# A change to a kernel

A Trainium2 kernel in Tile. Each change is traced through the code before it is run; then its result is given, and at the end why.

## The inputs

From the reference program:

~~~python
D_MODEL = 1024
BATCH = 1
SEQ = 1024
DEPTH = 1
CHUNK = 64
EPS = 1e-6
SSM_WIDTH = 512
SSM_GROUP = 16
SSM_GROUPS = SSM_WIDTH // SSM_GROUP
SSM_STATE = 64
DT_MIN = 1e-3
DT_MAX = 1e-1
ATT_HEADS = 8
HEAD_DIM = 128
ATT_WIDTH = ATT_HEADS * HEAD_DIM
Q_BLOCK = 128
N_BRANCHES = 2
IN_SPLITS = (
    SSM_WIDTH,
    SSM_WIDTH + ATT_WIDTH,
    SSM_WIDTH + 2 * ATT_WIDTH,
    SSM_WIDTH + 3 * ATT_WIDTH,
    SSM_WIDTH + 3 * ATT_WIDTH + ATT_HEADS,
    SSM_WIDTH + 3 * ATT_WIDTH + ATT_HEADS + D_MODEL,
)
IN_COLS = SSM_WIDTH + 3 * ATT_WIDTH + ATT_HEADS + N_BRANCHES * D_MODEL
PEER_HEADS = 8
PEER_KEYS = 128
PEER_EXPERTS = PEER_KEYS * PEER_KEYS
PEER_QUERY = 256
PEER_HALF = PEER_QUERY // 2
PEER_TOPK = 16
TOKEN_BLOCK = 128
kernel_name = "hybrid_s5_fox_peer_block"
~~~

The reference program's inputs, by name, type and shape:

~~~text
x: float32 [1, 1024, 1024]
mix_norm_g: float32 [1, 1024]
w_in: float32 [1, 1024, 5640]
ssm_a_re: float32 [1, 32, 64]
ssm_a_im: float32 [1, 32, 64]
ssm_log_step: float32 [1, 32]
ssm_b_re: float32 [1, 32, 64, 16]
ssm_b_im: float32 [1, 32, 64, 16]
ssm_c_re: float32 [1, 32, 16, 64]
ssm_c_im: float32 [1, 32, 16, 64]
ssm_d: float32 [1, 512]
ssm_w_glu: float32 [1, 512, 2048]
fox_forget_bias: float32 [1, 8]
q_norm_g: float32 [1, 128]
k_norm_g: float32 [1, 128]
w_out: float32 [1, 1024, 1024]
ffn_norm_g: float32 [1, 1024]
peer_w_query: float32 [1, 1024, 2048]
peer_sub_keys: float32 [1, 8, 2, 128, 128]
peer_u: float32 [1, 16384, 1024]
peer_v: float32 [1, 16384, 1024]
~~~

## The kernel

This version passes the check below. Parts that the changes do not touch are left out, as marked.

~~~python
import math
from contextlib import ExitStack, contextmanager
import concourse.bass as bass
import concourse.tile as tile
from concourse import mybir
from concourse._compat import with_exitstack
import concourse._compat as _compat
def _warn_once_fixed(msg, *args, **kwargs):
    kwargs.pop("level", None)
    pass
_compat.warn_once_per_call_stack = _warn_once_fixed
_compat.log.warn_once_per_call_stack = _warn_once_fixed
try:
    import concourse.bass as _b
    _b.log.warn_once_per_call_stack = _warn_once_fixed
except Exception:
    pass
FT = mybir.dt.float32
FR = mybir.dt.float32r
BF = mybir.dt.bfloat16
I32 = mybir.dt.int32
U32 = mybir.dt.uint32
AF = mybir.ActivationFunctionType
OP = mybir.AluOpType
AX = mybir.AxisListType.X
DVE, PE = mybir.EngineType.DVE, mybir.EngineType.PE
S = 1024
D = 1024
P = 128
GROUPS = ((0, 512), (512, 512))
DENSE = (1, 2, 3, 4, 5)
GATHERED = (0, 6, 7)
H = 8
L = 8
CH = 16
EPS = 1e-6
BESIDE = {"first": (0, 0), "att": (3, 1), "score": (0, 1), "resp": (3, 2),
          "branch": (4, 3), "glu": (1, 3), "out": (3, 4), "norm": (1, 2), "mix": (0, 0)}
SETUP, SCAN = 2, 3
PUMP_ACT, PUMP_ROW = 1.0, 5.1
BATCH = 32
NCAND = 60
PASSES = ((0, 0), (0, 1), (1, 0))
def passes(n, late=0):
    first = [z for z in PASSES if not z[late]]
    return [(k, *z) for k in range(n) for z in first] + [(k, *z) for k in range(n) for z in PASSES if z[late]]
@with_exitstack
def kernel_body(ctx: ExitStack, tc: tile.TileContext, x, w_in, w_f, w_query, w_out, w_glu,
# ... lines 49 to 51 left out
    const = ctx.enter_context(tc.tile_pool(name="const", bufs=1))
    dram = ctx.enter_context(tc.tile_pool(name="dram", bufs=1, space=bass.MemoryType.DRAM))
    psum = ctx.enter_context(tc.tile_pool(name="psum", bufs=1, space=bass.MemoryType.PSUM))
    def mm_bank(shape, dtype=FT):
        return psum.tile(shape, dtype, name="mm", bufs=2)
    def tp_bank(shape, dtype=FT):
        return psum.tile(shape, dtype, name="tp", bufs=2)
    idf = const.tile([P, P], FT)
    idb = const.tile([P, P], BF)
    later = const.tile([P, P], BF)
    with tc.tile_pool(name="setup", bufs=1) as sp:
        jp = sp.tile([P, P], I32)
        nc.gpsimd.iota(jp, pattern=[[1, P]], base=0, channel_multiplier=-1)
        nc.vector.tensor_scalar(idf, jp, 0.0, None, op0=OP.is_equal)
        nc.vector.tensor_copy(idb, idf)
        nc.vector.tensor_scalar(later, jp, 0.0, -1e30, op0=OP.is_gt, op1=OP.mult)
    none = const.tile([4, P], BF)
    nc.vector.memset(none, 0.0)
    iota = const.tile([P, P], FT)
    nc.gpsimd.iota(iota, pattern=[[1, P]], base=0, channel_multiplier=0,
                   allow_small_or_imprecise_dtypes=True)
    iotb = const.tile([P, 16], BF)
    nc.vector.tensor_copy(iotb, iota[:, :16])
    def row_bcast(pool, name, src, n, parts=P):
        t = pool.tile([parts, n], FT, name=name)
        nc.sync.dma_start(t, bass.AP(tensor=src.tensor, offset=src.offset, ap=[[0, parts], [1, n]]))
        return t
    qg = const.tile([P, 1], FT)
    kg = const.tile([P, 1], FT)
    fb = const.tile([H, 1], FT)
    def load_constants():
        for t, src in ((qg, q_g), (kg, k_g), (fb, f_bias)):
            nc.sync.dma_start(t, src)
        nc.vector.tensor_scalar(qg, qg, float(P) ** -0.5, None, op0=OP.mult)
    cum_end = const.tile([H, 1], FT)
    nc.vector.memset(cum_end, 0.0)
    s_carry = const.tile([P, 2, 16], FT)
    nc.vector.memset(s_carry, 0.0)
    d_u = dram.tile([S, 512], FT, name="d_u")
    d_ck = dram.tile([H, 4, S], FT, name="d_ck")
    d_cq = dram.tile([H, 4, S], FT, name="d_cq")
    d_k = [dram.tile([P, 2, S], FT, name=f"d_k{h}") for h in range(H)]
    d_v = [dram.tile([P, S // P, 2, P], FT, name=f"d_v{h}") for h in range(H)]
    d_m = [dram.tile([P, H, n], FT, name=f"d_m{g}") for g, (_, n) in enumerate(GROUPS)]
    d_sm = dram.tile([P, 32, 256], FT, name="d_sm")
    d_t = [dram.tile([P, H, n], FT, name=f"d_t{g}") for g, (_, n) in enumerate(GROUPS)]
    d_s2 = dram.tile([P, 4, 8, P], FT, name="d_s2")
    d_uT = [dram.tile([P, 16, 2, n // L], FT, name=f"d_uT{g}") for g, (_, n) in enumerate(GROUPS)]
    d_X = [dram.tile([P, 2, n // L, 16], FT, name=f"d_X{g}") for g, (_, n) in enumerate(GROUPS)]
    d_sw = dram.tile([P, 16, 2, P], FT, name="d_sw")
    d_sc = [dram.tile([2, P, 16, P], FT, name=f"d_sc{n}") for n in range(2)]
    d_bb = dram.tile([2, P, 16, CH], FT, name="d_bb")
    d_x = [dram.tile([P, D], FT, name=f"d_x{b}") for b in range(S // P)]
    d_h = [dram.tile([P, D], FT, name=f"d_h{b}") for b in range(S // P)]
    N1 = DENSE[0] * P
    d_hT = dram.tile([P, 8, 2, GROUPS[0][1] - N1], FT, name="d_hT")
    d_s = [dram.tile([P, 2, H, 2, 16], FT, name=f"d_s{b}") for b in range(S // P)]
    @contextmanager
    def in_order(engine):
        traced = nc.cur_bb.bb.instructions
        n = len(traced)
        yield
        traced = nc.cur_bb.bb.instructions
        behind = next((i for i in reversed(traced[:n]) if i.engine == engine), None)
        for i in traced[n:]:
            if i.engine == engine:
                if behind is not None:
                    tc.add_manual_dep(i, behind.name, mybir.DependencyInfo(
                        mybir.DependencyClass.NoSync, mybir.DependencyReason.DATA), reason="in_order")
                behind = i
    def rsqrt(pool, out_, m):
        t = pool.tile(list(m.shape), FT, name="rsq_t", bufs=2)
        nc.vector.tensor_scalar(out_.bitcast(I32), m.bitcast(I32), -0.5, 1597463007.0,
                                op0=OP.mult, op1=OP.add)
        for _ in range(3):
            nc.vector.scalar_tensor_tensor(t, out_, -0.5, out_, op0=OP.mult, op1=OP.mult)
            nc.vector.tensor_mul(t, t, m)
            nc.vector.scalar_tensor_tensor(out_, t, 1.5, out_, op0=OP.add, op1=OP.mult)
    def top16(v, best, at):
        for k in range(0, 16, 8):
            nc.vector.max(best[:, k:k + 8], v)
            nc.vector.max_index(at[:, k:k + 8], best[:, k:k + 8], v)
            if k == 0:
                nc.vector.match_replace(v, best[:, 0:8], v, -3.0e38)
    def transposed(dst, src):
        for half in range(2):
            pt = tp_bank([P, 4, P])
            for i in range(4):
                c = half * 4 + i
                nc.tensor.transpose(pt[:, i, :], src[:, c * P:(c + 1) * P], idf)
            hi = dst[:, half * 4:half * 4 + 4, 0, :]
            nc.scalar.activation(hi, pt, AF.Copy)
            nc.vector.tensor_sub(dst[:, half * 4:half * 4 + 4, 1, :], pt, hi)
    def stacked(dst, src, halves=slice(0, 2), groups=slice(0, 16)):
        for j, gh in enumerate(range(2)[halves]):
            for i in range(2):
                nc.sync.dma_start(dst[i * 64:(i + 1) * 64, j], src[i, gh * 64:(gh + 1) * 64, groups])
    def s5_setup():
        G2 = 16
        with tc.tile_pool(name="s5set", bufs=1, side="right") as sp:
            def load(name, src, shape):
                t = sp.tile(shape, FT, name=name)
                nc.sync.dma_start(t, src)
                return t
# ... lines 156 to 162 left out
            def small(name):
                return sp.tile([P, G2], FT, name=name)
            def ts(o, i, a, b=None, op0=OP.mult, op1=OP.add):
                if b is None:
                    nc.vector.tensor_scalar(o, i, a, None, op0=op0)
                else:
                    nc.vector.tensor_scalar(o, i, a, b, op0=op0, op1=op1)
            def stt(o, a, s, b, op0, op1):
                nc.vector.scalar_tensor_tensor(o, a, s, b, op0=op0, op1=op1)
            MAGIC = 12582912.0
            en, er, eq = small("en"), small("er"), small("eq")
            ei = sp.tile([P, G2], I32, name="ei")
# ... lines 175 to 230 left out
            lp = sp.tile([P, 2, 9, G2], FT, name="lp")
# ... lines 232 to 272 left out
            bbr, bbi = sp.tile(big, FT, name="bbr"), sp.tile(big, FT, name="bbi")
            tb = sp.tile(big, FT, name="tb")
# ... lines 275 to 282 left out
            def lam(part, lo, n):
                v = lp[:, part, lo:lo + n, :].rearrange("p n g -> p g n")
                return v[:, :, :, None].to_broadcast([P, G2, n, CH])
            def over(v, n):
                return v[:, :, None, :].to_broadcast([P, G2, n, CH])
            cor = sp.tile([P, G2, 9, CH], FT, name="cor")
            coi = sp.tile([P, G2, 9, CH], FT, name="coi")
            tc9 = sp.tile([P, G2, 9, CH], FT, name="tc9")
# ... lines 291 to 302 left out
            win = sp.tile([P, 2, G2, 8, CH], FT, name="win")
# ... lines 304 to 314 left out
            for g0 in range(0, G2, 2):
# ... lines 316 to 320 left out
                wt = sp.tile([P, 2, 2, P], FT, name="wt", bufs=2)
# ... lines 322 to 324 left out
            bb = sp.tile([P, 2, G2, CH], FT, name="bb")
            stacked(bb, d_bb)
            rep = sp.tile([P, 2, G2, 8, CH], FT, name="win")
            for gh in range(2):
                nc.vector.tensor_copy(rep[:, gh], over(bb[:, gh], 8))
            for g0 in range(0, 32, 4):
                gh, gg = divmod(g0, 16)
                co = sp.tile([P, 1, 4, P], FT, name="co", bufs=2)
# ... lines 333 to 337 left out
                kz = sp.tile([P, 4, 256], FT, name="kz", bufs=2)
# ... lines 339 to 348 left out
    lam_re = const.tile([P, 8, 2, 16], FT)
    lam_im = const.tile([P, 8, 2, 16], FT)
# ... lines 351 to 353 left out
    left = [0.0, 0.0]
    def pump(n, m=0):
        for i, (work, k) in enumerate(((pending, n), (gating, m))):
            left[i] += k
            while left[i] >= 1 and work:
                left[i] -= 1
                if next(work[0], True):
                    work.pop(0)
            if not work:
                left[i] = 0.0
    def front(g):
        t0, GT = GROUPS[g]
        NB, NC, B0 = GT // P, GT // L, t0 // P
        last_group = g + 1 == len(GROUPS)
        def hl_tile():
            return fe.tile([P, 8, 2, GT], FR, name="hT")
        def inverse_root(pool, o, m):
            nc.vector.tensor_scalar(m, m, 1.0 / D, EPS, op0=OP.mult, op1=OP.add)
            rsqrt(pool, o, m)
        def unit(src, part, kk=8):
            pump(*BESIDE[part])
            if g == 0 and part == "att":
                for _ in range(SETUP):
                    next(setup, None)
            parts = []
            for k0 in range(0, kk, 4):
                ws = fe.tile([P, 4, 2, 256], FR, name="ws", bufs=4)
                if g == 0:
                    raw = wp.tile([P, 4, 256], FT, name="wraw", bufs=2)
                    nc.sync.dma_start(raw, src[:, k0:k0 + 4, :])
                    nc.scalar.activation(ws[:, :, 0, :], raw, AF.Copy)
                    nc.vector.tensor_sub(ws[:, :, 1, :], raw, ws[:, :, 0, :])
                    kept = dram.tile([P, 4, 2, 256], FT, name=f"d_w{len(split)}")
                    nc.sync.dma_start(kept, ws.bitcast(FT))
                    split.append(kept)
                else:
                    nc.sync.dma_start(ws.bitcast(FT), split.pop(0))
                parts.append(ws)
            return parts
        def by_token(o, act, w, b, late=1):
            for n, (k, i, j) in enumerate(passes(8, late)):
                nc.tensor.matmul(o, act[:, k, i, b * P:(b + 1) * P], w[k // 4][:, k % 4, j, :],
                                 start=(n == 0), stop=(n == 23))
        def by_column(o, act, w, c, kk=8):
            for n, (k, i, j) in enumerate(passes(kk)):
                nc.tensor.matmul(o, w[k // 4][:, k % 4, i, c * P:(c + 1) * P], act[:, k, j, :],
                                 start=(n == 0), stop=(n == 3 * kk - 1))
        hT = hl_tile()
        with tc.tile_pool(name=f"nrm{g}", bufs=1, side="right", reuse_waits="tile") as sp:
            xs = []
            ms = sp.tile([P, NB], FT, name="ms")
            rs = sp.tile([P, NB], FT, name="rs")
            for b in range(NB):
                xb = sp.tile([P, D], FT, name="xb", bufs=NB)
                nc.sync.dma_start(xb, x[t0 + b * P:t0 + (b + 1) * P, :])
                sq = sp.tile([P, D], FT, name="sq", bufs=NB)
# ... lines 410 to 414 left out
            for b in range(NB):
                inverse_root(sp, rs[:, b:b + 1], ms[:, b:b + 1])
                hb = sp.tile([P, D], FT, name="sq", bufs=NB)
                nc.vector.scalar_tensor_tensor(hb, xs[b], rs[:, b:b + 1], gmix, op0=OP.mult, op1=OP.mult)
                transposed(hT[:, :, :, b * P:(b + 1) * P], hb)
        yield
        with tc.tile_pool(name=f"fg{g}", bufs=1, side="left", reuse_waits="tile") as sp:
            wf = sp.tile([P, 8, H], FT, name="wf")
            nc.sync.dma_start(wf, w_f)
            wfs = sp.tile([P, 8, 2, H], FR, name="wfs")
# ... lines 425 to 432 left out
            lg = sp.tile([H, GT], FT, name="lg")
            nc.vector.tensor_scalar(lg, pf, fb, None, op0=OP.add)
            ab = sp.tile([H, GT], FT, name="ab")
# ... lines 436 to 439 left out
            ones = sp.tile([H, GT], FT, name="ones")
            nc.vector.memset(ones, 1.0)
            cum = sp.tile([H, GT], FT, name="cum")
            nc.vector.tensor_tensor_scan(cum, ones, lg, cum_end, op0=OP.mult, op1=OP.add)
            nc.vector.tensor_copy(cum_end, cum[:, GT - 1:GT])
            rows = sp.tile([H, 5, GT], FR, name="rows")
# ... lines 446 to 454 left out
        with tc.tile_pool(name=f"upr{g}", bufs=1, side="right", reuse_waits="tile") as sp:
            for c in range(2):
                w = unit(w_in[c], "first")
                for b in range(NB):
                    pp = mm_bank([P, 256])
                    by_token(pp, hT, w, b)
                    ut = sp.tile([P, 256], FT, name="ut", bufs=2)
                    nc.scalar.activation(ut, pp, AF.Copy)
                    nc.sync.dma_start(d_u[t0 + b * P:t0 + (b + 1) * P, c * 256:(c + 1) * 256], ut)
        HC = 2 * NC
        def load_chunks(pool):
            uc = pool.tile([HC, L, 256], FT, name="uc")
            for e in range(2):
                nc.sync.dma_start(uc[e * NC:(e + 1) * NC], d_u[t0:t0 + GT, e * 256:(e + 1) * 256]
                                  .rearrange("(c t) n -> c t n", t=L))
            return uc
        def scan():
            with tc.tile_pool(name=f"scan{g}", bufs=1, side="right", reuse_waits="tile") as ip:
                uc = load_chunks(ip)
                up = ip.tile([HC, 16, L, CH], FT, name="up")
                uT = ip.tile([P, 16, 2, NC], FT, name="uT")
                swt = []
                for k0 in range(0, 16, 8):
                    sw = ip.tile([P, 8, 2, P], FT, name="sw", bufs=2)
                    nc.sync.dma_start(sw, d_sw[:, k0:k0 + 8])
                    swt.append(sw)
                X = ip.tile([P, 2, NC + 1, 16], FT, name="X")
                nc.vector.tensor_copy(up, uc.rearrange("c t (q h) -> c q t h", q=16))
                for q0 in range(0, 16, 4):
                    pt = tp_bank([P, 4, 2, NC])
                    for q in range(4):
                        nc.tensor.transpose(pt[:, q].rearrange("p e c -> p (e c)"),
                                            up[:, q0 + q].rearrange("c t h -> c (t h)"), idf[:HC, :HC])
                    nc.scalar.activation(uT[:, q0:q0 + 4], pt, AF.Copy)
                nc.sync.dma_start(d_uT[g], uT)
                nc.vector.tensor_copy(X[:, :, 0], s_carry)
                for g0 in range(0, 16, 2):
                    pt = psum.tile([P, 2, 2, NC], FT, name="S", bufs=2)
                    for gg in range(2):
                        e, k = divmod(g0 + gg, 8)
                        for gh in range(2):
                            for i in range(2):
                                nc.tensor.matmul(pt[gh * 64:gh * 64 + 64, gg, i, :],
                                                 swt[e][:, k, i, gh * 64:gh * 64 + 64],
                                                 uT[:, 2 * k + gh, e, :], start=True, stop=True)
                    nc.scalar.activation(X[:, :, 1:, g0:g0 + 2].rearrange("p i c g -> p g i c"), pt, AF.Copy)
                shape = [P, 8, 2, 16]
                def advance(to, re, im, state, swapped):
                    t1 = ip.tile(shape, FT, name="t1", bufs=2)
                    t2 = ip.tile(shape, FT, name="t2", bufs=2)
                    nc.vector.tensor_mul(t1, re, state)
                    nc.vector.tensor_mul(t2, im, swapped)
                    nc.vector.tensor_add(to, to, t1)
                    nc.vector.tensor_add(to, to, t2)
                one_re = lam_re[:, 0:1].to_broadcast(shape)
                one_im = lam_im[:, 0:1].to_broadcast(shape)
                runs = X[:, :, 1:].rearrange("p i (s j) g -> p s j i g", s=8)
                for j in range(1, NC // 8):
                    advance(runs[:, :, j], one_re, one_im, runs[:, :, j - 1], runs[:, :, j - 1, ::-1, :])
                for s0 in range(0, NC, 8):
                    s = X[:, :, s0:s0 + 1].rearrange("p i s g -> p s i g")
                    advance(X[:, :, s0 + 1:s0 + 9].rearrange("p i s g -> p s i g"), lam_re, lam_im,
                            s.to_broadcast(shape), s[:, :, ::-1, :].to_broadcast(shape))
                nc.vector.tensor_copy(s_carry, X[:, :, NC])
                nc.sync.dma_start(d_X[g], X[:, :, :NC])
        if g:
            scan()
            yield
        ap_ctx = ExitStack()
        sp = ap_ctx.enter_context(tc.tile_pool(name=f"att{g}", bufs=1, side="left", reuse_waits="tile"))
        pj = apart[0] if g else sp
        for hp in range(4):
# ... lines 527 to 530 left out
            raws = []
            ss = pj.tile([P, 2, NB, 2], FT, name="ss", bufs=2)
            rs = pj.tile([P, 2, NB, 2], FT, name="rs", bufs=2)
            for qk in range(2):
                w = unit(w_in[2 + 4 * qk + hp], "att")
                raw = pj.tile([P, NB, 2, P], FT, name="qkraw", bufs=2)
                for b in range(NB):
# ... lines 538 to 540 left out
                    for h in range(2):
                        sq = pj.tile([P, P], FT, name="sq")
# ... lines 543 to 547 left out
            for qk, gv in ((0, qg), (1, kg)):
                raw = raws[qk]
                nc.vector.tensor_mul(raw, raw, rs[:, qk, :, :, None].to_broadcast([P, NB, 2, P]))
                xT = sp.tile([P, 2, 2, GT], FR, name=("qT", "kT")[qk])
# ... lines 552 to 562 left out
            vs = sp.tile([P, 2, NB, 2, P], FR, name="vs")
# ... lines 564 to 568 left out
            if not last_group:
                for h in range(2):
                    nc.sync.dma_start(d_k[2 * hp + h][:, :, t0:t0 + GT], kT[:, h].bitcast(FT))
                    nc.sync.dma_start(d_v[2 * hp + h][:, B0:B0 + NB], vs[:, h].bitcast(FT))
            wg = unit(w_in[18 + hp], "att")
            for h in range(2):
                hd = 2 * hp + h
                n_keys = t0 + GT
                rk = sp.tile([4, S], FR, name="rk")
                nc.gpsimd.dma_start(rk[:, :n_keys], d_ck[hd, :, :n_keys])
                rq = sp.tile([4, GT], FR, name="rq")
                nc.gpsimd.dma_start(rq, d_cq[hd, :, t0:t0 + GT])
                keys = [(kT[:, h], t0)]
                if g:
                    kp = sp.tile([P, 2, t0], FR, name="kp")
                    nc.gpsimd.dma_start(kp, d_k[hd][:, :, :t0])
                    vp = sp.tile([P, B0, 2, P], FR, name="vp")
# ... lines 586 to 588 left out
                for b in range(NB):
                    ps = psum.tile([P, S], FT, name="S", bufs=2)
# ... lines 591 to 602 left out
                    nm = sp.tile([P, 1], FT, name="nm", bufs=4)
                    nc.vector.tensor_reduce(nm, ps[:, :n], axis=AX, op=OP.max, negate=True)
                    pr = sp.tile([P, n], FT, name=f"pr{b}")
                    sm = sp.tile([P, 1], FT, name="sm", bufs=4)
                    nc.scalar.activation(pr, ps[:, :n], AF.Exp, bias=nm, accum_out=sm)
                    ri = sp.tile([P, 1], FT, name="ri", bufs=4)
                    nc.vector.reciprocal(ri, sm)
                    nc.vector.tensor_scalar(pr, pr, ri, 2.0, op0=OP.mult, op1=OP.mult)
                    probs.append(pr)
                    pump(*BESIDE["score"])
                pa = mm_bank([P, GT])
                by_column(pa, hT, wg, h)
                ta = sp.tile([P, GT], FT, name="ta")
                nc.scalar.activation(ta, pa, AF.Tanh, scale=0.5)
                po = psum.tile([P, GT], FT, name="S", bufs=2)
                for kb in range(B0 + NB):
# ... lines 619 to 622 left out
                    pT = sp.tile([P, 2, GT], FR, name="pT", bufs=2)
# ... lines 624 to 634 left out
                nc.sync.dma_start(d_m[g][:, hd, :], ta)
        ap_ctx.close()
        ap_ctx = ExitStack()
        sp = ap_ctx.enter_context(tc.tile_pool(name=f"ssm{g}", bufs=1, side="left", reuse_waits="tile"))
        dsk = sp.tile([HC, 256], FT, name="dsk")
        for e in range(2):
            nc.sync.dma_start(dsk[e * NC:(e + 1) * NC],
                              bass.AP(tensor=d_skip.tensor, offset=d_skip.offset + e * 256, ap=[[0, NC], [1, 256]]))
        uc = load_chunks(sp)
        nc.vector.tensor_mul(uc, uc, dsk[:, None, :].to_broadcast([HC, L, 256]))
        ip_ctx = ExitStack()
        ip = ip_ctx.enter_context(tc.tile_pool(name=f"resp{g}", bufs=1, side="left", reuse_waits="tile"))
        uT = ip.tile([P, 16, 2, NC], FT, name="uT")
        nc.sync.dma_start(uT, d_uT[g])
        X = ip.tile([P, 2, NC, 16], FT, name="X")
        stacked(X, d_X[g].rearrange("p i c g -> i p c g"), groups=slice(0, NC))
        for k0 in range(0, 8, 4):
            smt = ip.tile([P, 2, 2, 4, P], FT, name="sw", bufs=3)
            nc.sync.dma_start(smt.rearrange("p a b k m -> p (a b) k m"), d_s2[:, :, k0:k0 + 4, :])
            sct = ip.tile([P, 2, 2, 4, P], FT, name="sw", bufs=3)
            for e in range(2):
                stacked(sct[:, :, e], d_sc[1], groups=slice(8 * e + k0, 8 * e + k0 + 4))
            for gh in range(2):
                pump(*BESIDE["resp"])
                pt = mm_bank([P, 4, 2, NC])
                for k in range(4):
                    for e in range(2):
                        nc.tensor.matmul(pt[:, k, e, :], smt[:, gh, e, k, :], uT[:, 2 * (k0 + k) + gh, e, :],
                                         start=True, stop=False)
                        nc.tensor.matmul(pt[:, k, e, :], sct[:, gh, e, k, :], X[:, gh, :, 8 * e + k0 + k],
                                         start=False, stop=True)
                yg = ip.tile([P, 4, HC], FT, name="yg", bufs=2)
                nc.scalar.activation(yg, pt.rearrange("p k e c -> p k (e c)"), AF.Copy)
                pb = tp_bank([HC, 4, L, CH])
                for k in range(4):
                    nc.tensor.transpose(pb[:, k].rearrange("c t h -> c (t h)"), yg[:, k, :], idf)
                dst = uc.rearrange("c t (k b h) -> c t k b h", b=2, h=CH)[:, :, k0:k0 + 4, gh, :]
                nc.vector.tensor_add(dst, dst, pb.rearrange("c k t h -> c t k h"))
        ip_ctx.close()
        ip = ap_ctx.enter_context(tc.tile_pool(name=f"glu{g}", bufs=1, side="left", reuse_waits="tile"))
        yT = ip.tile([P, 4, 2, GT], FR, name="yT")
        for cb in range(2):
            yf = ip.tile([P, 2, NC, L], FT, name="yf", bufs=2)
            for l0 in range(0, L, 4):
                pt = tp_bank([P, 4, 2, NC])
                for t in range(4):
                    nc.tensor.transpose(pt[:, t].rearrange("p e c -> p (e c)"),
                                        uc[:, l0 + t, cb * P:(cb + 1) * P], idf[:HC, :HC])
                nc.scalar.activation(yf.rearrange("p e c t -> p t e c")[:, l0:l0 + 4], pt, AF.Gelu_apprx_tanh)
            for e in range(2):
                yv = yf[:, e].rearrange("p c t -> p (c t)")
                nc.vector.tensor_copy(yT[:, 2 * e + cb, 0, :], yv)
                nc.vector.tensor_sub(yT[:, 2 * e + cb, 1, :], yv, yT[:, 2 * e + cb, 0, :])
        for q in range(4):
            w = unit(w_in[14 + q], "branch")
            pg = psum.tile([P, 2, GT], FT, name="S", bufs=2)
            for c in range(2):
                by_column(pg[:, c, :], hT, w, c)
                t = sp.tile([P, GT], FT, name="tsg", bufs=2)
                nc.scalar.activation(t, pg[:, c, :], AF.Tanh, scale=0.5)
                nc.sync.dma_start(d_t[g][:, 2 * q + c, :], t)
        mT = hl_tile()
        for q in range(4):
# ... lines 698 to 700 left out
            for c in range(2):
                pg = mm_bank([P, GT])
                by_column(pg, yT, wgate, c, 4)
                t = ip.tile([P, GT], FT, name="tg", bufs=2)
                nc.scalar.activation(t, pg, AF.Tanh, scale=0.5)
                ts = ip.tile([P, GT], FT, name="ts", bufs=2)
# ... lines 707 to 710 left out
            for c in range(2):
                mg = ip.tile([P, GT], FT, name="mg", bufs=2)
# ... lines 713 to 720 left out
        with tc.tile_pool(name=f"mix{g}", bufs=1, side="left", reuse_waits="tile") as sp:
            h2T = sp.tile([P, 8, 2, GT], FR, name="h2T")
            nx = ExitStack()
            mp = nx.enter_context(tc.tile_pool(name=f"res{g}", bufs=1, side="left", reuse_waits="tile"))
            gffn = row_bcast(mp, "gffn", g_ffn, D)
            xs = []
            for b in range(NB):
                xb = mp.tile([P, D], FT, name="xb", bufs=NB)
# ... lines 729 to 738 left out
            ms = mp.tile([P, NB], FT, name="ms")
            rs = mp.tile([P, NB], FT, name="rs")
            for b in range(NB):
                nc.sync.dma_start(d_x[B0 + b], xs[b])
                sq = mp.tile([P, D], FT, name="sq", bufs=2)
                nc.scalar.activation(sq, xs[b], AF.Square, accum_out=ms[:, b:b + 1])
            for b in range(NB):
                inverse_root(mp, rs[:, b:b + 1], ms[:, b:b + 1])
                hb = mp.tile([P, D], FT, name="sq", bufs=2)
# ... lines 748 to 756 left out
            sp = nx.enter_context(tc.tile_pool(name=f"query{g}", bufs=1, side="left", reuse_waits="tile"))
            tops = [sp.tile([P, 2, H, 2, 16], FT, name="tops", bufs=NB) for _ in range(NB)]
# ... lines 759 to 763 left out
            for h in range(H):
                w = unit(w_query[h], "mix")
                sk = sp.tile([P, 2, P], FT, name="sk", bufs=2)
                nc.sync.dma_start(sk, sub_keys[:, 2 * h:2 * h + 2, :])
                qs = []
                for c in range(2):
                    pq = mm_bank([P, GT])
                    by_column(pq, h2T, w, c)
                    q = sp.tile([P, GT], FT, name="q", bufs=2)
                    nc.scalar.activation(q, pq, AF.Copy)
                    qs.append(q)
                for b in range(0, NB, 2):
# ... lines 776 to 780 left out
                    sc = sp.tile([P, 2, 2, P], FT, name="sc", bufs=2)
# ... lines 782 to 789 left out
    SEGS = ((0, 1, 0, 16), (1, 2, 16, 8), (3, 5, 32, 4), (8, 8, 52, 1))
    def select(b, gathers):
        top = ep.tile([P, 2, H, 2, 16], FT, name="top")
        nc.sync.dma_start(top, d_s[b])
        sv, si = top[:, 0], top[:, 1].bitcast(U32)
        sf = ep.tile([P, H, 2, 16], BF, name="sf")
        nc.vector.tensor_copy(sf, si)
        cs = ep.tile([P, H, NCAND], FT, name="cs")
# ... lines 798 to 802 left out
        bs = ep.tile([P, H, 16], FT, name="bs")
        pi = ep.tile([P, P], U32, name="pi")
        for h in range(H):
            top16(cs[:, h, :], bs[:, h, :], pi[:, h * 16:(h + 1) * 16])
        ps = ep.tile([P, 2, P], U32, name="ps")
        ab = ep.tile([P, 2, P], FT, name="ab")
        q = ep.tile([P, 2, P], FT, name="pq")
# ... lines 810 to 822 left out
        ah = ep.tile([P, 2, P], BF, name="ps")
        nc.vector.tensor_copy(ah, ab)
        e = ep.tile([P, 2, P], FT, name="pq")
        for c in range(2):
            for h0 in range(0, H, 4):
                hs = slice(h0, h0 + 4)
                shape = [P, 4, 16, 16]
                eq = ep.tile(shape, BF, name="top")
# ... lines 831 to 835 left out
        if gathers:
            gt = ep.tile([P, H, 16], FT, name="gt", bufs=2)
        else:
            gt = ep.tile([P, H, 16], FT, name="cs")
        nc.vector.tensor_sub(gt, bs, bs[:, :, 0:1].to_broadcast([P, H, 16]))
        nc.scalar.activation(gt, gt, AF.Exp)
        z = ep.tile([P, H], FT, name="z")
# ... lines 843 to 848 left out
        if gathers:
            idx = ep.tile([P, P], I32, name="idx", bufs=2)
# ... lines 851 to 854 left out
    def turned(e, gt, pool):
        pt = tp_bank([P, 3, P])
        for i, v in enumerate((e[:, 0], e[:, 1], gt)):
            nc.tensor.transpose(pt[:, i, :], v, idf)
        eT = pool.tile([P, 3, P], FT, name="eT", bufs=1)
        nc.scalar.activation(eT, pt, AF.Copy)
        return eT
    def experts(b, idx, gt):
        h2 = gp.tile([P, D], FT, name="h2")
        nc.sync.dma_start(h2, d_h[b])
        acc = gp.tile([P, D], FT, name="acc")
        nc.sync.dma_start(acc, d_x[b])
        dots = gp.tile([P, P], FT, name="dots")
# ... lines 868 to 873 left out
        def fetch(table, k):
            r = rows[table, k] = row_tile()
            at = idx[:, k:k + 1]
            if table:
                if k % BATCH == 0:
                    second[0] = gp.tile([P, BATCH], I32, name="second", bufs=2)
                    nc.vector.tensor_scalar(second[0], idx[:, k:k + BATCH], 1.0, None, op0=OP.add)
                at = second[0][:, k % BATCH:k % BATCH + 1]
            nc.gpsimd.indirect_dma_start(out=r, out_offset=None, in_=halves,
                                         in_offset=bass.IndirectOffsetOnAxis(ap=at, axis=0))
        def use(table, k):
# ... lines 885 to 890 left out
            if (k + 1) % BATCH == 0:
                of = slice(k + 1 - BATCH, k + 1)
                dt = dots[:, of]
                t = gp.tile([P, BATCH], FT, name="t")
# ... lines 895 to 911 left out
    def gathered():
        for i, b in enumerate(GATHERED):
            if i and i + 1 < len(GATHERED):
                chosen.append(select(GATHERED[i + 1], True))
            yield from experts(b, *chosen[i])
    row_pools = []
    row_at = [0]
    def row_tile():
        n = sum(m for _, m in row_pools)
        i = row_at[0] % n
        row_at[0] += 1
        for p, m in row_pools:
            if i < m:
                return p.tile([P, D], FT, name="r", bufs=m)
            i -= m
    ND = len(DENSE)
    TD = ND * P
    TH = TD // 2
    CF = 2
    C4 = 4
    C8 = 8
    TG = 16
    TS = 4
    LAG = 16
    AHEAD = tuple(r for r in range(P) if r % 4 == 3)
    d_g = [dram.tile([n, P, TD // TG, C4, TG], FT, name=f"d_g{i}") for i, n in enumerate((CF, P // C4 - CF))]
    d_a = dram.tile([len(AHEAD), P, TD], FT, name="d_a")
    dense_ctx, gates_ctx = ExitStack(), ExitStack()
    dense_hT = []
    def gates(b, sp, bufs, found, then):
# ... lines 942 to 945 left out
        def marks(t1):
            shape = [P, TS, P]
            one = sp.tile(shape, FT, name="one", bufs=3)
            two = sp.tile(shape, FT, name="two", bufs=3)
            for i, v in enumerate((one, two)):
                nc.vector.tensor_tensor(v, iota[:, None, :].to_broadcast(shape),
                                        eT[:, i, t1:t1 + TS, None].to_broadcast(shape), op=OP.is_equal)
            for t in range(TS):
                nc.scalar.activation(two[:, t, :], two[:, t, :], AF.Copy, scale=eT[:, 2, t1 + t:t1 + t + 1])
            made.append((one, two))
        marks(0)
        marks(TS)
        for t0 in range(0, P, TG):
            sg = sp.tile([P, P // C4, C4, TG], FT, name="sg", bufs=bufs)
# ... lines 960 to 975 left out
    def first_gates():
        sp = gates_ctx.enter_context(tc.tile_pool(name="gates0", bufs=1, side="right"))
        blocks = [b for b in DENSE if b * P < GROUPS[0][1]]
        found = select(blocks[0], False)
        for _ in range(LAG):
            yield
        for b in blocks[1:]:
            found = yield from gates(b - 1, sp, 2, found, lambda: select(b, False))
        yield from gates(blocks[-1], sp, 2, found, lambda: None)
    def dense_input(h2T):
        dp = dense_ctx.enter_context(tc.tile_pool(name="dhT", bufs=1, side="right"))
        hT = dp.tile([P, 8, 2, TD], FR, name="dhT")
        n0 = GROUPS[0][1] - N1
        nc.gpsimd.dma_start(hT[:, :, :, :n0], d_hT)
        for k in range(8):
            nc.gpsimd.dma_start(hT[:, k, :, n0:], h2T[:, k, :, :TD - n0])
        dense_hT.append(hT)
    def dense():
        hT = dense_hT[0]
        dctx = dense_ctx
        row_pools.append((dctx.enter_context(tc.tile_pool(name="rows1", bufs=1, side="right")), 2))
        dn = dctx.enter_context(tc.tile_pool(name="dense", bufs=1, side="left", reuse_waits="tile"))
        def act(r):
            parts = []
            for k0 in range(0, 8, 4):
                raw = dn.tile([P, 4, P], FT, name="uraw", bufs=3)
                nc.sync.dma_start(raw, ut[r, :, k0:k0 + 4, :])
                us = dn.tile([P, 4, 2, P], FR, name="us", bufs=3)
# ... lines 1004 to 1006 left out
            ag = dn.tile([P, TD], FT, name="ag", bufs=3)
# ... lines 1008 to 1016 left out
        vp = dctx.enter_context(tc.tile_pool(name="values", bufs=1, side="left", reuse_waits="tile"))
        early = [vp.tile([P, 2, TD], FR, name="w", bufs=C8) for _ in range(1)]
        def last_gates(sp):
            found = select(last_blocks[0], False)
            for _ in range(LAG):
                yield
            for b in last_blocks[1:]:
                found = yield from gates(b - 1, sp, 2, found, lambda: select(b, False))
            yield from gates(last_blocks[-1], sp, 2, found, lambda: chosen.append(select(GATHERED[1], True)))
        with tc.tile_pool(name="gates", bufs=1, side="left", reuse_waits="tile") as sp:
# ... lines 1027 to 1032 left out
        op = dctx.enter_context(tc.tile_pool(name="output", bufs=1, side="left", reuse_waits="tile"))
        acc = op.tile([P, ND, D], FT, name="acc")
        for r0 in range(0, P, C8):
            ws = []
            for r in range(r0, r0 + C8):
                pump(PUMP_ROW)
                if r % C4 == 0:
                    gs = op.tile([P, TD // TG, C4, TG], FT, name="gs", bufs=2)
                    nc.sync.dma_start(gs, d_g[r // C4 >= CF][r // C4 % CF if r // C4 < CF else r // C4 - CF])
                if r in AHEAD:
                    ag = dn.tile([P, TD], FT, name="ag", bufs=3)
# ... lines 1044 to 1046 left out
                w = early.pop() if early else vp.tile([P, 2, TD], FR, name="w", bufs=C8)
# ... lines 1048 to 1052 left out
            for dh in range(2):
                pv = [psum.tile([P, 2, 512], FT, name="S", bufs=2) for _ in range(ND // 2)]
# ... lines 1055 to 1057 left out
                for i, w in enumerate(ws):
                    r = r0 + i
                    raw = vp.tile([P, 512], FT, name="vraw", bufs=2)
                    c0 = D + dh * 512
                    nc.sync.dma_start(raw, uv[r * P:(r + 1) * P, c0:c0 + 512])
                    vs = vp.tile([P, 2, 512], FR, name="vs", bufs=2)
# ... lines 1064 to 1084 left out
    fe = fe_ctx.enter_context(tc.tile_pool(name="fe", bufs=1, side="left", reuse_waits="tile"))
    wp_ctx = ExitStack()
    wp = wp_ctx.enter_context(tc.tile_pool(name="wraw", bufs=1, side="right"))
# ... lines 1088 to 1096 left out
    ep = ctx.enter_context(tc.tile_pool(name="ep", bufs=1, side="right"))
    gp = ctx.enter_context(tc.tile_pool(name="gp", bufs=1, side="right"))
    row_pools.append((gp, 4))
    apart.append(apart_ctx.enter_context(tc.tile_pool(name="apart", bufs=1, side="right")))
# ... lines 1101 to 1107 left out
_OUT = ((1, 1024, 1024), "float32")
# ... lines 1109 to 1112 left out
    def units(w, k):
        return c(w.reshape(k, 128, -1, 256).transpose(2, 1, 0, 3))
    w = a["w_in"]
    wi = np.concatenate([w[:, :3584], w[:, 3592:]], axis=1)
    def states(v):
        return c(v.reshape(16, 2, 64, -1).transpose(1, 2, 0, 3).reshape(128, 16, -1))
# ... lines 1119 to 1142 left out
def kernel(**inputs):
# ... lines 1144 to 1150 left out
    for name, a in _layout(inputs).items():
        arrays[f"in_{name}_dram"] = a
        args.append(nc.dram_tensor(f"in_{name}_dram", a.shape, _mybir.dt.from_np(a.dtype),
# ... lines 1154 to 1156 left out
    o = nc.dram_tensor("out_0_dram", shape, dt, kind="ExternalOutput").ap()
# ... lines 1158 to 1163 left out
~~~

## The check

Each version is built for the chip and then run in the instruction-level simulator with its race detector on. The run must end, and the outputs must be finite and agree with the reference within bounds. A version can fail by a data race, a semaphore race, a deadlock, NaN or inf, wrong values, a read of memory that it has not written, or a refusal by the build. The simulator fills memory that was never written with NaN and refuses most reads of bytes that still belong to an earlier tile. Tile gives a tile its slot at its first write; tiles of one tag take their slots in the order in which the code first writes them, while other ready work may be reordered; a deadlock over slots is found when the kernel is built. The race detector takes semaphore waits and drains, with what follows from them, as order. Queue order serves between TensorE's matmuls and transposes, except in the row-tile case below; on another engine it does not order a compute instruction's write after an earlier compute instruction's read, whatever the distance. It also counts as data races, when nothing orders them, two engines on one PSUM bank and 32-partition quadrant, reads included; two matmuls from different row tiles of one tiling mode into one bank and quadrant; and two Pool instructions in which different Q7 cores both read or both write the same 16 partitions, the cores being counted from each operand's start partition. A wait on an engine's compute instruction covers its earlier compute instructions. Most reads of SBUF or PSUM bytes last written under another tensor's name are refused, padding included.

## Change 1, to the kernel above

~~~diff
--- before.py
+++ after.py
@@ -35,7 +35,7 @@
 CH = 16
 EPS = 1e-6
 BESIDE = {"first": (0, 0), "att": (3, 1), "score": (0, 1), "resp": (3, 2),
-          "branch": (4, 3), "glu": (1, 3), "out": (3, 4), "norm": (1, 2), "mix": (0, 0)}
+          "branch": (4, 3), "glu": (1, 4), "out": (4, 4), "norm": (1, 2), "mix": (0, 0)}
 SETUP, SCAN = 2, 3
 PUMP_ACT, PUMP_ROW = 1.0, 5.1
 BATCH = 32
@@ -97,6 +97,7 @@
     d_t = [dram.tile([P, H, n], FT, name=f"d_t{g}") for g, (_, n) in enumerate(GROUPS)]
     d_s2 = dram.tile([P, 4, 8, P], FT, name="d_s2")
     d_uT = [dram.tile([P, 16, 2, n // L], FT, name=f"d_uT{g}") for g, (_, n) in enumerate(GROUPS)]
+    d_yT = [dram.tile([P, 4, 2, n], FT, name=f"d_yT{g}") for g, (_, n) in enumerate(GROUPS)]
     d_X = [dram.tile([P, 2, n // L, 16], FT, name=f"d_X{g}") for g, (_, n) in enumerate(GROUPS)]
     d_sw = dram.tile([P, 16, 2, P], FT, name="d_sw")
     d_sc = [dram.tile([2, P, 16, P], FT, name=f"d_sc{n}") for n in range(2)]
@@ -413,7 +414,8 @@
             if g == 0:
                 load_constants()
             for b in range(NB):
-                inverse_root(sp, rs[:, b:b + 1], ms[:, b:b + 1])
+                if b % 2 == 0:
+                    inverse_root(sp, rs[:, b:b + 2], ms[:, b:b + 2])
                 hb = sp.tile([P, D], FT, name="sq", bufs=NB)
                 nc.vector.scalar_tensor_tensor(hb, xs[b], rs[:, b:b + 1], gmix, op0=OP.mult, op1=OP.mult)
                 transposed(hT[:, :, :, b * P:(b + 1) * P], hb)
@@ -517,8 +519,63 @@
                             s.to_broadcast(shape), s[:, :, ::-1, :].to_broadcast(shape))
                 nc.vector.tensor_copy(s_carry, X[:, :, NC])
                 nc.sync.dma_start(d_X[g], X[:, :, :NC])
+        def response():
+            ap_ctx = ExitStack()
+            sp = ap_ctx.enter_context(tc.tile_pool(name=f"ssm{g}", bufs=1, side="right", reuse_waits="tile"))
+            dsk = sp.tile([HC, 256], FT, name="dsk")
+            for e in range(2):
+                nc.sync.dma_start(dsk[e * NC:(e + 1) * NC],
+                                  bass.AP(tensor=d_skip.tensor, offset=d_skip.offset + e * 256, ap=[[0, NC], [1, 256]]))
+            uc = load_chunks(sp)
+            nc.vector.tensor_mul(uc, uc, dsk[:, None, :].to_broadcast([HC, L, 256]))
+            ip_ctx = ExitStack()
+            ip = ip_ctx.enter_context(tc.tile_pool(name=f"resp{g}", bufs=1, side="right", reuse_waits="tile"))
+            uT = ip.tile([P, 16, 2, NC], FT, name="uT")
+            nc.sync.dma_start(uT, d_uT[g])
+            X = ip.tile([P, 2, NC, 16], FT, name="X")
+            stacked(X, d_X[g].rearrange("p i c g -> i p c g"), groups=slice(0, NC))
+            for k0 in range(0, 8, 4):
+                smt = ip.tile([P, 2, 2, 4, P], FT, name="sw", bufs=3)
+                nc.sync.dma_start(smt.rearrange("p a b k m -> p (a b) k m"), d_s2[:, :, k0:k0 + 4, :])
+                sct = ip.tile([P, 2, 2, 4, P], FT, name="sw", bufs=3)
+                for e in range(2):
+                    stacked(sct[:, :, e], d_sc[1], groups=slice(8 * e + k0, 8 * e + k0 + 4))
+                for gh in range(2):
+                    pump(*BESIDE["resp"])
+                    pt = mm_bank([P, 4, 2, NC])
+                    for k in range(4):
+                        for e in range(2):
+                            nc.tensor.matmul(pt[:, k, e, :], smt[:, gh, e, k, :], uT[:, 2 * (k0 + k) + gh, e, :],
+                                             start=True, stop=False)
+                            nc.tensor.matmul(pt[:, k, e, :], sct[:, gh, e, k, :], X[:, gh, :, 8 * e + k0 + k],
+                                             start=False, stop=True)
+                    yg = ip.tile([P, 4, HC], FT, name="yg", bufs=2)
+                    nc.scalar.activation(yg, pt.rearrange("p k e c -> p k (e c)"), AF.Copy)
+                    pb = tp_bank([HC, 4, L, CH])
+                    for k in range(4):
+                        nc.tensor.transpose(pb[:, k].rearrange("c t h -> c (t h)"), yg[:, k, :], idf)
+                    dst = uc.rearrange("c t (k b h) -> c t k b h", b=2, h=CH)[:, :, k0:k0 + 4, gh, :]
+                    nc.vector.tensor_add(dst, dst, pb.rearrange("c k t h -> c t k h"))
+            ip_ctx.close()
+            ip = ap_ctx.enter_context(tc.tile_pool(name=f"act{g}", bufs=1, side="right", reuse_waits="tile"))
+            yT = ip.tile([P, 4, 2, GT], FR, name="yT")
+            for cb in range(2):
+                yf = ip.tile([P, 2, NC, L], FT, name="yf", bufs=2)
+                for l0 in range(0, L, 4):
+                    pt = tp_bank([P, 4, 2, NC])
+                    for t in range(4):
+                        nc.tensor.transpose(pt[:, t].rearrange("p e c -> p (e c)"),
+                                            uc[:, l0 + t, cb * P:(cb + 1) * P], idf[:HC, :HC])
+                    nc.scalar.activation(yf.rearrange("p e c t -> p t e c")[:, l0:l0 + 4], pt, AF.Gelu_apprx_tanh)
+                for e in range(2):
+                    yv = yf[:, e].rearrange("p c t -> p (c t)")
+                    nc.vector.tensor_copy(yT[:, 2 * e + cb, 0, :], yv)
+                    nc.vector.tensor_sub(yT[:, 2 * e + cb, 1, :], yv, yT[:, 2 * e + cb, 0, :])
+            nc.sync.dma_start(d_yT[g], yT.bitcast(FT))
+            ap_ctx.close()
         if g:
             scan()
+            response()
             yield
         ap_ctx = ExitStack()
         sp = ap_ctx.enter_context(tc.tile_pool(name=f"att{g}", bufs=1, side="left", reuse_waits="tile"))
@@ -572,6 +629,8 @@
                     nc.sync.dma_start(d_v[2 * hp + h][:, B0:B0 + NB], vs[:, h].bitcast(FT))
             wg = unit(w_in[18 + hp], "att")
             for h in range(2):
+                if g == 0 and hp == SCAN and h == 1:
+                    response()
                 hd = 2 * hp + h
                 n_keys = t0 + GT
                 rk = sp.tile([4, S], FR, name="rk")
@@ -610,10 +669,23 @@
                     nc.vector.tensor_scalar(pr, pr, ri, 2.0, op0=OP.mult, op1=OP.mult)
                     probs.append(pr)
                     pump(*BESIDE["score"])
-                pa = mm_bank([P, GT])
-                by_column(pa, hT, wg, h)
-                ta = sp.tile([P, GT], FT, name="ta")
-                nc.scalar.activation(ta, pa, AF.Tanh, scale=0.5)
+                if h == 0:
+                    tas = []
+                    for hh in range(2):
+                        pa = mm_bank([P, GT])
+                        by_column(pa, hT, wg, hh)
+                        ta = sp.tile([P, GT], FT, name="ta", bufs=2)
+                        nc.scalar.activation(ta, pa, AF.Tanh, scale=0.5)
+                        tas.append(ta)
+                else:
+                    w = unit(w_in[14 + hp], "branch")
+                    for c in range(2):
+                        pa = mm_bank([P, GT])
+                        by_column(pa, hT, w, c)
+                        t = sp.tile([P, GT], FT, name="tsg")
+                        nc.scalar.activation(t, pa, AF.Tanh, scale=0.5)
+                        nc.sync.dma_start(d_t[g][:, 2 * hp + c, :], t)
+                ta = tas[h]
                 po = psum.tile([P, GT], FT, name="S", bufs=2)
                 for kb in range(B0 + NB):
                     b0 = max(0, kb - B0)
@@ -635,64 +707,9 @@
                 nc.sync.dma_start(d_m[g][:, hd, :], ta)
         ap_ctx.close()
         ap_ctx = ExitStack()
-        sp = ap_ctx.enter_context(tc.tile_pool(name=f"ssm{g}", bufs=1, side="left", reuse_waits="tile"))
-        dsk = sp.tile([HC, 256], FT, name="dsk")
-        for e in range(2):
-            nc.sync.dma_start(dsk[e * NC:(e + 1) * NC],
-                              bass.AP(tensor=d_skip.tensor, offset=d_skip.offset + e * 256, ap=[[0, NC], [1, 256]]))
-        uc = load_chunks(sp)
-        nc.vector.tensor_mul(uc, uc, dsk[:, None, :].to_broadcast([HC, L, 256]))
-        ip_ctx = ExitStack()
-        ip = ip_ctx.enter_context(tc.tile_pool(name=f"resp{g}", bufs=1, side="left", reuse_waits="tile"))
-        uT = ip.tile([P, 16, 2, NC], FT, name="uT")
-        nc.sync.dma_start(uT, d_uT[g])
-        X = ip.tile([P, 2, NC, 16], FT, name="X")
-        stacked(X, d_X[g].rearrange("p i c g -> i p c g"), groups=slice(0, NC))
-        for k0 in range(0, 8, 4):
-            smt = ip.tile([P, 2, 2, 4, P], FT, name="sw", bufs=3)
-            nc.sync.dma_start(smt.rearrange("p a b k m -> p (a b) k m"), d_s2[:, :, k0:k0 + 4, :])
-            sct = ip.tile([P, 2, 2, 4, P], FT, name="sw", bufs=3)
-            for e in range(2):
-                stacked(sct[:, :, e], d_sc[1], groups=slice(8 * e + k0, 8 * e + k0 + 4))
-            for gh in range(2):
-                pump(*BESIDE["resp"])
-                pt = mm_bank([P, 4, 2, NC])
-                for k in range(4):
-                    for e in range(2):
-                        nc.tensor.matmul(pt[:, k, e, :], smt[:, gh, e, k, :], uT[:, 2 * (k0 + k) + gh, e, :],
-                                         start=True, stop=False)
-                        nc.tensor.matmul(pt[:, k, e, :], sct[:, gh, e, k, :], X[:, gh, :, 8 * e + k0 + k],
-                                         start=False, stop=True)
-                yg = ip.tile([P, 4, HC], FT, name="yg", bufs=2)
-                nc.scalar.activation(yg, pt.rearrange("p k e c -> p k (e c)"), AF.Copy)
-                pb = tp_bank([HC, 4, L, CH])
-                for k in range(4):
-                    nc.tensor.transpose(pb[:, k].rearrange("c t h -> c (t h)"), yg[:, k, :], idf)
-                dst = uc.rearrange("c t (k b h) -> c t k b h", b=2, h=CH)[:, :, k0:k0 + 4, gh, :]
-                nc.vector.tensor_add(dst, dst, pb.rearrange("c k t h -> c t k h"))
-        ip_ctx.close()
         ip = ap_ctx.enter_context(tc.tile_pool(name=f"glu{g}", bufs=1, side="left", reuse_waits="tile"))
         yT = ip.tile([P, 4, 2, GT], FR, name="yT")
-        for cb in range(2):
-            yf = ip.tile([P, 2, NC, L], FT, name="yf", bufs=2)
-            for l0 in range(0, L, 4):
-                pt = tp_bank([P, 4, 2, NC])
-                for t in range(4):
-                    nc.tensor.transpose(pt[:, t].rearrange("p e c -> p (e c)"),
-                                        uc[:, l0 + t, cb * P:(cb + 1) * P], idf[:HC, :HC])
-                nc.scalar.activation(yf.rearrange("p e c t -> p t e c")[:, l0:l0 + 4], pt, AF.Gelu_apprx_tanh)
-            for e in range(2):
-                yv = yf[:, e].rearrange("p c t -> p (c t)")
-                nc.vector.tensor_copy(yT[:, 2 * e + cb, 0, :], yv)
-                nc.vector.tensor_sub(yT[:, 2 * e + cb, 1, :], yv, yT[:, 2 * e + cb, 0, :])
-        for q in range(4):
-            w = unit(w_in[14 + q], "branch")
-            pg = psum.tile([P, 2, GT], FT, name="S", bufs=2)
-            for c in range(2):
-                by_column(pg[:, c, :], hT, w, c)
-                t = sp.tile([P, GT], FT, name="tsg", bufs=2)
-                nc.scalar.activation(t, pg[:, c, :], AF.Tanh, scale=0.5)
-                nc.sync.dma_start(d_t[g][:, 2 * q + c, :], t)
+        nc.sync.dma_start(yT.bitcast(FT), d_yT[g])
         mT = hl_tile()
         for q in range(4):
             wgate = unit(w_glu[4 + q], "glu", 4)
@@ -743,7 +760,8 @@
                 sq = mp.tile([P, D], FT, name="sq", bufs=2)
                 nc.scalar.activation(sq, xs[b], AF.Square, accum_out=ms[:, b:b + 1])
             for b in range(NB):
-                inverse_root(mp, rs[:, b:b + 1], ms[:, b:b + 1])
+                if b % 2 == 0:
+                    inverse_root(mp, rs[:, b:b + 2], ms[:, b:b + 2])
                 hb = mp.tile([P, D], FT, name="sq", bufs=2)
                 nc.vector.scalar_tensor_tensor(hb, xs[b], rs[:, b:b + 1], gffn, op0=OP.mult, op1=OP.mult)
                 nc.sync.dma_start(d_h[B0 + b], hb)
~~~

### Trace

1. Hunks in order.
- `BESIDE`: "glu" becomes (1, 4), "out" becomes (4, 4); pump counts only.
- `d_yT`: two DRAM tiles [128, 4, 2, 512], FT.
- Norm and mix: `inverse_root` runs on column pairs, for even b.
- `response()`: the old ssm, resp and GELU code, its pools now on side "right"; it ends with a DMA into `d_yT[g]`.
- Calls: after `scan()` for g=1; for g=0 at hp == 3, h == 1.
- Attention: at h == 0 both `wg` columns go into two `ta` tiles; at h == 1 the "branch" unit goes into `tsg` and `d_t`.
- Old blocks removed; `yT` in the glu pool is loaded from `d_yT[g]`.

2. Does the pairwise root read an unwritten column? NB = 512/128 = 4, so b = 0 takes columns 0:2 and b = 2 takes 2:4; no index reaches 5. In the mix part the loop with `accum_out=ms[:, b:b + 1]` runs for all b before the root loop. In the norm part the loop over b that fills `ms` also stands ahead, its accumulating line left out; the old code already had two loops. `inverse_root` scales `m` in place, once per column still. `rs[:, 1:2]` is written at b = 0 and read at b = 1. `rsq_t` becomes [128, 2], taken from `m.shape`. No fault.

3. Is the weight cache still popped in the order in which it was filled? Group 0 appends to `split` in `unit`, and group 1 does `split.pop(0)`. The "branch" unit now comes inside hp, at h == 1, in both groups: after `wg`, before the next hp's query unit. `response()` calls no `unit`. The sequence is therefore the same for g = 0 and g = 1, and its shapes match.

4. Can `ws` (four slots) lock? `wg` holds two. At h == 0 both `by_column(pa, hT, wg, hh)` calls consume it. At h == 1 `w` takes two more. The next hp's first unit needs slots of `wg`, whose last reader was traced at h == 0. No cycle.

5. `ta`, two slots: hp = 0 writes ta0 and ta1 at h == 0; `ta = tas[h]` gives ta0 to h = 0 and ta1 to h = 1, each stored by `nc.sync.dma_start(d_m[g][:, hd, :], ta)`. hp = 1's first tile waits for ta0's store, already traced; its second for ta1's store, also traced. At hp = 3 the same. `tsg` has one slot: c = 1 waits for c = 0's DMA, which needs nothing later.

6. PSUM: mm has 2 banks, tp 2, and S two tiles of 1024 fp32, that is 4 banks: 8. The branch products move from S to mm, [128, 512] fp32 being one bank. Each `pa` is evacuated by the Tanh at once. `response()` holds mm and tp only within its gh trip. In `pt` the pair start=True/stop=False then start=False/stop=True runs per (k, e) without another start between, so the zero-region rule of the Trainium skill (a `first_mm` clears the whole bank's bits) does no harm: a finished column's data stays.

7. Does `response()` for g = 0 read what setup has not yet written? It needs `d_s2`, `d_sc[1]`, `d_uT[0]` and `d_X[0]`. Setup advances in `unit` only for "att" parts with g == 0. The last such unit is `wg = unit(w_in[18 + hp], "att")` at hp = 3, which precedes the h loop. So at hp = 3, h = 1 setup has had exactly as many visible steps as at the old place after attention. The lines near the head of the hp loop, where `scan()` for g = 0 presumably stands, are left out; nothing printed puts it later than h == 1, and SCAN names the same hp.

8. `d_yT`: `response()` writes the whole tile from `yT.bitcast(FT)`. All four rows 2*e + cb are filled, both halves, before that. The read in glu follows in trace order under the same DRAM name, so Tile orders it. The FR destination is loaded as FT bits, as `ws` is; the values were rounded when written as FR, and the bits survive.

9. Do right-hand pools nest? In g = 0, ssm0 opens; resp0 opens and closes; act0 opens; `ap_ctx.close()` ends both. A pump in between could open `gates0` on the right above them. For g = 0 gates need `d_s`, written at the end of `front(0)`, so the lists should be empty. For g = 1 the call stands before the second yield, while `ep`, `gp` and `apart` are opened by the driver; its filling of `pending` and `gating` is partly left out. `select` needs `ep`, and `apart` must exist for g = 1 attention after that yield, so work is plausibly appended later; this is not proved.

10. Fewer pumps happen in g = 1 through "resp"; "glu" and "out" rise to offset. Where the drain of the remainder stands is left out.

11. Space on the right at `response()`: 1024 + 8192 + 8192 + 8192 + 24576 + 4096 = 54272 bytes, against scan's 8192*3 + 16384 + 8320 + 4096 = 53376. Growth is 896. The attention pool grows by 2048 (`ta`) + 2048 (`tsg`) = 4096 bytes.

12. Is g = 1 attention too full? Printed tiles: fe 65536; att 66560 plus 384 for small ones; const about 4128; ep about 10656; gp 25472; apart about 8960; gates0 30208. Sum about 211904, against about 208 KiB usable. About 1 KiB is left, with attention's left-out lines outside the sum. Whether all of these are open at once depends on left-out driver lines, so the total cannot be formed. `tsg` went from two slots to one, which relieves this place. The risk remains open.

13. `sp` after attention now names a closed pool until the mix part. The printed glu lines use `ip` (`tg`, `ts`, `mg`); the left-out ones there are not judged. `mT` shares `hT`'s slot; all `hT` readers now precede it sooner.

14. Weighing: no race, value or slot fault follows from the printed lines. The riskiest new access is the `d_yT` reload, closed by `nc.sync.dma_start(d_yT[g], yT.bitcast(FT))` traced before it in both groups. The remaining danger is a build refusal for space in g = 1 attention. The forecast is a pass.

Verdict before the run: it passes the check (chance of passing: 73 in 100).

### Result

The version passed the check. It also gave the right result on a Trainium2 chip.

## Why change 1 passed

A near version produced NaN or inf:

~~~text
NonfiniteError: d_yT0_115 has 524288 nan elements, 100%
~~~

From that version to this one:

~~~diff
--- before.py
+++ after.py
@@ -586,6 +586,4 @@
                     pass
                 scan()
-            if g == 0 and hp == SCAN + 1:
-                response()
             raws = []
             ss = pj.tile([P, 2, NB, 2], FT, name="ss", bufs=2)
@@ -632,4 +630,6 @@
             wg = unit(w_in[18 + hp], "att")
             for h in range(2):
+                if g == 0 and hp == SCAN and h == 1:
+                    response()
                 hd = 2 * hp + h
                 n_keys = t0 + GT
~~~

The easiest place to break is the new round trip through `d_yT`. Before the change, `yT` was computed in the same pool that the glu matmuls read; now glu does `nc.sync.dma_start(yT.bitcast(FT), d_yT[g])`, and the only writer is the last DMA of `response()`. For g = 1 the call follows `scan()`. For g = 0 it depends on one guard: `if g == 0 and hp == SCAN and h == 1:`. With `SCAN = 3` and `for hp in range(4)`, that guard is met once, at hp = 3, h = 1, before glu. All four rows `2 * e + cb`, both halves, are written first.

The near version guarded the call with `hp == SCAN + 1`, which is 4. The loop ends at 3, so `response()` never ran for g = 0 and the reload read untouched DRAM. The message fits: tensor `d_yT0_115`, 128 × 4 × 2 × 512 = 524288 elements, 100% nan, the simulator's fill for unwritten memory. The two versions differ only in the place and condition of this call.

The deciding rule is that a buffer must be written before it is read; the code gives the trip count, and the check's statement gives the NaN fill. The near version on a chip: not run.

The trace in hindsight. The forecast was right. Steps 7 and 8 decided it: the call falls inside the loop at hp = 3, h = 1, and the whole of `d_yT` is written before glu reads it.

Step 6 is false in "holds mm and tp only within its gh trip": `response()` also takes `tp_bank` in the `l0` loop before the Gelu. Step 12 is false in "`tsg` went from two slots to one, which relieves this place": the two-slot `tsg` lay in `ssm{g}`, so attention gains 2048 bytes.

The totals of 54272, 53376 and 211904 recount correctly. Steps 9, 10 and 12 rest on left-out driver lines. The pass settles the pool nesting and the space; it does not show which pools were open together.

To carry over. When a computation moves behind a condition inside a loop and hands its result over through DRAM, evaluate the condition against the loop's real range for each group and confirm that it is met before the first read.
